# A change to a kernel

A Trainium2 kernel in raw Bass. Each change is traced through the code before it is run; then its result is given, and at the end why.

## The inputs

From the reference program:

~~~python
D_MODEL = 1024
BATCH = 1
SEQ = 256
DEPTH = 2
HEAD_DIM = 64
N_HEAD_SLOTS = D_MODEL // HEAD_DIM
MIX_WIDTH = N_HEAD_SLOTS * HEAD_DIM
HEADS_PER_MIXER = N_HEAD_SLOTS // 2
KV_HEADS = 2
GROUP = HEADS_PER_MIXER // KV_HEADS
HQ = HEADS_PER_MIXER * HEAD_DIM
KVW = KV_HEADS * HEAD_DIM
Q_BLOCK = 128
NSA_CMP_LEN = 32
NSA_CMP_STRIDE = 16
NSA_SEL_LEN = 64
NSA_SEL_TOP = 8
NSA_WINDOW = 512
NSA_FORCE = 1e4
SWA_WINDOW = 128
MOBA_BLOCK = 256
MOBA_TOP = 3
MOBA_Q_CHUNK = 32
REL_BUCKETS = 32
REL_MAX_DIST = 128
D_FF = ((8 * D_MODEL // 3 + 255) // 256) * 256
RMS_EPS = 1e-6
NEG = -1e30
AB_WIDTH = HQ + 6 * KVW + 3 * HEADS_PER_MIXER + HQ + 2 * KVW
CD_WIDTH = HQ + 2 * KVW + 3 * HQ
N_EVEN = (DEPTH + 1) // 2
N_ODD = DEPTH // 2
DEPTH_2 = 1
MIX_WIDTH_2 = D_MODEL
D_CONV = MIX_WIDTH_2 // 2
D_SSM = MIX_WIDTH_2 - D_CONV
CONV_HEAD_DIM = 64
CONV_HEADS = D_CONV // CONV_HEAD_DIM
CONV_WIDTH = 3
SSM_GROUP_CH = 16
SSM_GROUPS = D_SSM // SSM_GROUP_CH
SSM_STATE = 64
N_MOD = 9
def setup_inputs(seed=0):
    out = dict(first_inputs(seed))
    for name, value in second_inputs(seed + 1).items():
        if name != "x":
            out[name + "_2"] = value
    return out
def setup_inputs(seed=0):
    import zlib
    import numpy as np
    out = dict(_drawn_inputs(seed))
    spreads = {}
    factors = {'swa_sinks': 8.0,
     'b_mod_2': 3.171,
     'ffn1_norm_2': 8.0,
     'mix_norm_2': 3.829,
     'lambda_re_2': 64.0,
     'lambda_im_2': 29.6,
     'log_dt_2': 40.12,
     'ssm_b_re_2': 42.832,
     'ssm_b_im_2': 39.384,
     'ssm_c_re_2': 44.232,
     'ssm_c_im_2': 34.904,
     'glu_b_2': 56.613,
     'out_norm_conv_2': 35.513,
     'out_norm_ssm_2': 32.341,
     'ffn2_norm_2': 8.0}
    for name, (base, spread) in spreads.items():
        noise = np.random.default_rng([zlib.crc32(name.encode()), seed]).standard_normal(out[name].shape)
        drawn = base * np.exp(spread * noise) if base else spread * noise
        out[name] = __import__('jax').numpy.asarray(drawn.astype(out[name].dtype))
    for name, factor in factors.items():
        out[name] = (out[name] * factor).astype(out[name].dtype)
    return out
~~~

## The kernel

This version passes the check below. Parts that the changes do not touch are left out, as marked.

~~~python
import math
from contextlib import ExitStack
import numpy as np
import concourse.bass as bass
from concourse import mybir
NEG = -1e30
RAW, HL, AHEAD = 5, 6, 4
COLS, HALF = 2048, 1024
WORK0, NWORK = 4, 4
# ... lines 10 to 16 stand in the diff
    return [("flip", 128), ("ohA", 384), ("ohB", 384)]
def offsets(items):
# ... lines 19 to 23 left out
def stream_plan():
    def mods(first, n):
        return [("mod", 2 * first + i, COLS) for i in range(2 * n)]
    def ws(name, n):
        return [("w", (name, i), COLS) for i in range(n)]
# ... lines 29 to 35 left out
    def weave(main, extra):
        out, e = [], list(extra)
        for i, x in enumerate(main):
            out.append(x)
            want = (i + 1) * len(extra) // len(main)
            while len(extra) - len(e) < want:
# ... lines 42 to 48 stand in the diff
    plan += weave(ffn("f1"), mods(24, 8))
    plan += weave(ffn("f2"), mods(32, 8))
    plan += ws("in2", 8) + ws("glu", 1) + ws("o2", 4)
    plan += weave(ffn("f3"), mods(40, 2))
    return plan
class Prog:
# ... lines 55 to 61 left out
    def wait(self, eng, toks):
        best = {}
        for t in toks:
            if t is not None and t[1] > best.get(t[0], 0):
                best[t[0]] = t[1]
        for s, v in best.items():
            if self.seen[eng].get(s, 0) < v:
                self.seen[eng][s] = v
                self.q[eng].append(("w", s, v))
    def do(self, eng, fn, after=(), inc=True):
        self.wait(eng, after)
        self.q[eng].append(("i", fn, self.sem[eng] if inc else None, 1))
# ... lines 74 to 77 left out
    def prev(self, eng):
        return (eng, self.n[eng]) if self.n[eng] else None
    def all(self):
        return [self.prev(e) for e in ("pe", "act", "dve", "pool")]
    def dma(self, eng, out, in_, name, after=()):
        if name not in self.dsem:
            self.dsem[name] = self.ctx.enter_context(self.nc.semaphore("d_" + name))
            self.dn[name] = 0
        self.wait(eng, after)
        self.q[eng].append(("i", lambda e: e.dma_start(out, in_), self.dsem[name], 16))
        self.dn[name] += 16
        return ("d_" + name, self.dn[name])
    def play(self, name, e):
        for it in self.q[name]:
# ... lines 92 to 94 left out
            else:
                r = it[1](e)
                if it[2] is not None:
                    r.then_inc(it[2], it[3])
class Ring:
    def __init__(self, items):
        self.items, self.free, self.n = items, [[] for _ in items], 0
    def take(self):
        i = self.n % len(self.items)
        self.n += 1
        return i, self.items[i], self.free[i]
    def give(self, i, *toks):
        self.free[i] = [t for t in toks]
def build(nc, xT, small, ssm, consts, firsts, WS, scratch, out):
    fp32 = mybir.dt.float32
    f32r = mybir.dt.float32r
    i32 = mybir.dt.int32
    A = mybir.AluOpType
    F = mybir.ActivationFunctionType
    X_AX = mybir.AxisListType.X
    so, sw = offsets(small_items())
    co, cw = offsets(const_items())
    plan = stream_plan()
    ctx = ExitStack()
    with ctx:
        P = Prog(nc, ctx)
        def sb(name, shape, dt=fp32):
            return ctx.enter_context(nc.sbuf_tensor(name, shape, dt))
        PS = ctx.enter_context(nc.psum_tensor("PS", [128, 8, 512], fp32))
        SM = sb("SM", [128, sw])
        CN = sb("CN", [128, cw])
        rawt = sb("raw", [128, RAW, COLS])
        HI = sb("HI", [128, HL, HALF], f32r)
        LO = sb("LO", [128, HL, HALF], f32r)
        X = sb("X", [128, 8, 256])
        TMP = sb("TMP", [128, 8, 256])
        SQ = sb("SQ", [128, 8, 256])
        HH = sb("HH", [128, 8, 256], f32r)
        HLo = sb("HLo", [128, 8, 256], f32r)
        ones = sb("ones", [128, 128])
        nones = sb("nones", [128, 128])
        MV = sb("MV", [128, 168])
        AV = sb("AV", [128, 8])
        GV = sb("GV", [128, 8])
# ... lines 139 to 145 left out
        SCW = 13312
        SC = sb("SC", [128, SCW])
        def S(n):
            o, w = so[n]
            return SM[:, o:o + w]
        def C(n):
            o, w = co[n]
            return CN[:, o:o + w]
        def pe(fn, *after, inc=True):
            return P.do("pe", fn, after, inc)
        def dve(fn, *after, chain=True):
            return P.do("dve", fn, after + ((P.prev("dve"),) if chain else ()))
        def act(fn, *after, chain=True):
            return P.do("act", fn, after + ((P.prev("act"),) if chain else ()))
        def pool(fn, *after, chain=True):
            return P.do("pool", fn, after + ((P.prev("pool"),) if chain else ()))
        def mm(o, l, r, start, stop, *after, inc=False):
            return pe(lambda e: e.matmul(o, l, r, start=start, stop=stop, skip_group_check=True), *after, inc=inc)
        def mm3(o, l, r, start, stop, *after, inc=False):
            mm(o, l[0], r[0], start, False, *after)
            mm(o, l[0], r[1], False, False)
            return mm(o, l[1], r[0], False, stop, inc=inc)
        def tt(o, a, b, op):
            return lambda e: e.tensor_tensor(o, a, b, op)
        def ts(o, a, s1, s2, o1, o2=None):
            if o2 is None:
                return lambda e: e.tensor_scalar(o, a, s1, None, o1)
            return lambda e: e.tensor_scalar(o, a, s1, s2, o1, o2)
        def stt(o, a, s, b, o1, o2):
            return lambda e: e.scalar_tensor_tensor(o, a, s, b, o1, o2)
        def fn(o, a, f, **k):
            return lambda e: e.activation(o, a, f, **k)
        work = Ring([PS[:, WORK0 + i, :] for i in range(NWORK)])
# ... lines 179 to 190 stand in the diff
        st = {"load": 0, "unit": 0, "w": 0}
        free = {}
# ... lines 193 to 196 left out
        where = {p[1]: i for i, p in enumerate(plan) if p[0] != "mod"}
        units = [(j, h) for j, p in enumerate(plan) for h in range(1 if p[0] == "raw" else 2)]
# ... lines 199 to 205 stand in the diff
                if j >= RAW and (j - RAW) not in free:
                    break
                ready[j] = P.dma("sp", rawt[:, j % RAW, :], WS[j], f"r{j % RAW}", free.get(j - RAW, ()))
                st["load"] += 1
        def gemv(j, half):
# ... lines 211 to 218 left out
            for k in range(4 * half, 4 * half + 4):
# ... lines 220 to 224 left out
                else:
                    t = dve(stt(o, w[:, k, :], vec[:, k:k + 1], o, A.mult, A.add), taken[j, k % 2], chain=False)
# ... lines 227 to 246 stand in the diff
                return False
# ... lines 248 to 263 left out
        def catch_up(n, ahead=0):
            while st["unit"] < min(n + 1 + ahead, len(units)):
                if not prepare(*units[st["unit"]]):
                    assert st["unit"] > n, (units[n], units[st["unit"]])
# ... lines 268 to 273 stand in the diff
            for _ in range(12):
# ... lines 275 to 288 stand in the diff
            j = where[key]
            if plan[j][0] == "raw":
                free[j] = [tok]
            else:
                hl_free[slot[j, half]] = [tok]
            load_more()
        def re2(w, pat, **k):
            return tuple(x.rearrange(pat, **k) for x in w)
        def at2(w, f):
            return tuple(f(x) for x in w)
        load_more()
        def stats(srcs, n, slot, toks):
            b, ps, bf = work.take()
            for k, s in enumerate(srcs):
                t = act(fn(SQ[:, k, :], s, F.Square), *toks[min(k, len(toks) - 1)],
                        *([P.prev("pe")] if k == 0 else []), chain=False)
# ... lines 305 to 332 stand in the diff
                    chain=False)
            return [t] * n
        def catch_up_mod(col):
# ... lines 336 to 341 stand in the diff
                b, ps, bf = work.take()
                for h in range(2):
                    half = (2 * pr + h) * 2 // nt
                    w, tw = weight(key, half)
# ... lines 346 to 353 left out
        def linear_tm(key, halves, parts_of):
            for half in halves:
                w, tw = weight(key, half)
                w = re2(w, "p (k n) -> p k n", k=8)
                for qt in range(2):
                    o, first, bf = parts_of(half, qt)
                    for k in range(8):
                        t = mm3(o, at2(H2[k], lambda x: x[:, qt * 128:qt * 128 + 128]),
                                at2(w, lambda x: x[:, k, :]), first and k == 0, k == 7, tw, *bf,
                                inc=(k == 7))
# ... lines 364 to 369 stand in the diff
                for k in range(8):
# ... lines 371 to 425 stand in the diff
                work.give(b, th)
                hi, hap, hf = hid.take()
# ... lines 428 to 430 left out
                pend.append((j, hi, hap, t2))
                if len(pend) > 2:
# ... lines 433 to 439 stand in the diff
        W0 = 8704
        sring = Ring([SC[:, W0 + i * 512:W0 + (i + 1) * 512] for i in range(3)])
# ... lines 442 to 448 stand in the diff
        CP = sqf[:, 1152:1392].rearrange("p (q n) -> p q n", q=2)
        CT = TMP[:, 0:4, :].rearrange("p a b -> p (a b)").rearrange("p (h n) -> p h n", h=8)
# ... lines 451 to 453 left out
        dt_, th, n_, r_, s1, c1, cs, sn = Wv[0:8]
        x1, x2, x3 = Wv[8:11]
        nr, ni, d1, d2, qr, qi = Wv[10:16]
        kint = sb("kint", [128, 16], i32)
        def put(eng, f, need=None):
            later.append(lambda: eng(f, t_s, P.prev(need) if need else None))
# ... lines 460 to 482 left out
        put(act, fn(s1, r_, F.Sin, scale=0.5), "dve")
# ... lines 484 to 500 left out
        put(dve, tt(d2, nr, S("lim"), A.mult))
        put(dve, tt(qi, qi, d2, A.subtract))
# ... lines 503 to 533 stand in the diff
            started.add(key)
            return mm(o, l, r, first, stop, *after, accfree[0], inc=inc)
        def o_ap(banks, pr, half, qt):
            return PS[half * 64:half * 64 + 64, banks + pr // 2, (pr % 2) * 256 + qt * 128:(pr % 2) * 256 + qt * 128 + 128]
        def dense(q0, ktile, vcol, bh, banks, tin, gate=None, sink=False, before=0, last=True):
# ... lines 539 to 605 left out
            return t2
# ... lines 607 to 612 stand in the diff
        def drain():
            t = None
            while line["a"]:
                x, f2, f3 = line["a"].pop(0)
                line["b"].append((f2(*x), f3))
                if len(line["b"]) > 1:
                    x, f3 = line["b"].pop(0)
                    t = f3(*x)
            while line["b"]:
                x, f3 = line["b"].pop(0)
                t = f3(*x)
            return t
        def evac_fm(dst0):
            def sink(pr, ps, t):
                d = FMT[:, dst0:dst0 + 2, :].rearrange("p a b -> p (a b)")
                return [act(fn(d, ps, F.Copy), t, chain=False)]
# ... lines 629 to 638 stand in the diff
            w, tw = weight(name, 0)
# ... lines 640 to 656 left out
        values_only(("ab", 7), 128)
        b, ps, bf = work.take()
# ... lines 659 to 698 stand in the diff
            b, ps, bf = work.take()
# ... lines 700 to 704 left out
            s3 = CP[:, qt, 0:8 * nk].rearrange("p (h k) -> p h k", h=8)
            t = dve(stt(s3, ps[:, 0:8 * nk].rearrange("p (h k) -> p h k", h=8), 0.125,
# ... lines 707 to 743 stand in the diff
        tk = modulate(24, 32, S("nw")[:, 16:24])
        t = ffn("f0", tk)
        add_normed(40, S("nw")[:, 24:32], t)
        started.clear()
        tk = modulate(48, 56, S("nw")[:, 32:40])
        for i in range(6):
            linear_fm(("cd", i), H2, tk, 8, 2, evac_fm(2 * i))
# ... lines 751 to 798 stand in the diff
        bar = P.all()
        TB = SC[:, 0:8192].rearrange("p (i c t) -> p i c t", i=16, c=2)
        TR, TI = TB[:, :, 0, :], TB[:, :, 1, :]
        BT = SC[:, 8192:9216].rearrange("p (c u s) -> p c u s", c=2, u=4)
        CRE, CIM = SC[:, 9216:9728], SC[:, 9728:10240]
        BB = SC[:, 10240:11264].rearrange("p (c n) -> p c n", c=2)
# ... lines 805 to 851 left out
        tk = modulate(72, 80, S("nw")[:, 48:56])
# ... lines 853 to 855 left out
        tk = modulate(96, 104, S("f1n"))
        t = ffn("f2", tk)
        add_gated(112, 0.5, t)
        tk = modulate(120, 128, S("mxn"))
# ... lines 860 to 865 left out
        bar = P.all()
# ... lines 867 to 903 left out
        def scan(i, vi, m, tv, tv2):
            ra = rr[:, i:i + 1].to_broadcast([128, 256])
            dve(lambda e: e.tensor_tensor_scan(m[1], ra, m[0], 0.0, A.mult, A.add), tv, tv2, chain=False)
# ... lines 907 to 918 stand in the diff
            ut, rows, col = i // 4, slice(32 * (i % 4), 32 * (i % 4) + 32), slice(i * 32, i * 32 + 32)
            oo = PS[rows, ut // 2, (ut % 2) * 256:(ut % 2) * 256 + 256]
# ... lines 921 to 938 left out
        for ph, sink in enumerate((sink_c, sink_v, sink_b)):
# ... lines 940 to 945 left out
        tg = []
# ... lines 947 to 960 left out
        for j in range(4):
            t = act(fn(SQR[:, j, :], GE[:, j, :], F.Copy), tg[j], *bar)
            t = dve(tt(SLR[:, j, :], GE[:, j, :], SQR[:, j, :].bitcast(fp32), A.subtract), t)
# ... lines 964 to 969 stand in the diff
            for j in range(4):
                dve(tt(src[:, j, :], src[:, j, :], r, A.mult), t, chain=False)
# ... lines 972 to 976 left out
        tk = modulate(144, 152, S("f2n"))
# ... lines 978 to 984 left out
        P.wait("sp", [t])
# ... lines 986 to 1003 left out
    fo, fw = offsets(first_items())
    out, first = np.zeros((128, cw), np.float32), np.zeros((128, fw), np.float32)
    def put(n, a):
        dst, o = (out, co[n][0]) if n in co else (first, fo[n][0])
        dst[:a.shape[0], o:o + a.shape[1]] = a
# ... lines 1009 to 1029 left out
def kernel(**inputs):
# ... lines 1031 to 1042 left out
    pairs = np.concatenate([np.r_[t * 64:t * 64 + 64, (t + 4) * 64:(t + 4) * 64 + 64] for t in range(4)])
    plan = stream_plan()
    WS = np.zeros((len(plan), 128, COLS), f32)
    mod_w = f["mod_w"].reshape(4, 1024, 3072)
    w2 = f["w_mod_2"][0]
    ab = f["w_in_ab"][0]
# ... lines 1049 to 1053 left out
    ff = {"f0": (f["ffn_w_in"][0][:, :2816], f["ffn_w_in"][0][:, 2816:], f["ffn_w_out"][0]),
          "f1": (f["ffn_w_in"][1][:, :2816], f["ffn_w_in"][1][:, 2816:], f["ffn_w_out"][1]),
# ... lines 1056 to 1062 stand in the diff
        if kind == "mod":
            a = mod_w[key // 12][:, (key % 12) * 256:(key % 12) * 256 + 256] if key < 48 \
                else w2[:, (key - 48) * 256:(key - 48) * 256 + 256]
            a = fm(a)
        elif key[0] in ("ab", "cd", "in2"):
            m, cs = {"ab": (ab, abc), "cd": (cd, cdc), "in2": (in2, i2c)}[key[0]]
            a = tiles(m[:, np.concatenate(cs)[key[1] * 256:key[1] * 256 + 256]])
        elif key[0] in ("abo", "cdo", "o2"):
            m = {"abo": abo, "cdo": cdo, "o2": f["w_out_2"][0]}[key[0]]
            a = tiles(m[:, key[1] * 256:key[1] * 256 + 256])
# ... lines 1073 to 1080 stand in the diff
            a = tiles(np.concatenate([g[:, c], u[:, c]], 1))
        else:
# ... lines 1083 to 1088 left out
    so, sw = offsets(small_items())
    small = np.zeros((128, sw), f32)
    def put(n, a):
        small[:a.shape[0], so[n][0]:so[n][0] + a.shape[1]] = a
# ... lines 1093 to 1105 left out
    put("ssmd", col(f["ssm_d_2"]))
    put("lre", st(f["lambda_re_2"]))
# ... lines 1108 to 1114 stand in the diff
                         block_diag(f["ssm_c_re_2"][0].transpose(0, 2, 1)),
                         block_diag(f["ssm_c_im_2"][0].transpose(0, 2, 1))], 1)
    consts, firsts = shape_constants()
# ... lines 1118 to 1122 left out
    scratch = nc.dram_tensor("scratch", [16, 384], dt, kind="Internal").ap()
# ... lines 1124 to 1128 left out
~~~

## The check

Each version is built for the chip and then run in the instruction-level simulator with its race detector on. The run must end, and the outputs must be finite and agree with the reference within bounds. A version can fail by a data race, a semaphore race, a deadlock, NaN or inf, wrong values, a read of memory that it has not written, or a refusal by the build. The simulator fills memory that was never written with NaN and refuses most reads of bytes that still belong to an earlier tile. The race detector takes semaphore waits and drains, with what follows from them, as order. Queue order serves between TensorE's matmuls and transposes, except in the row-tile case below; on another engine it does not order a compute instruction's write after an earlier compute instruction's read, whatever the distance. It also counts as data races, when nothing orders them, two engines on one PSUM bank and 32-partition quadrant, reads included; two matmuls from different row tiles of one tiling mode into one bank and quadrant; and two Pool instructions in which different Q7 cores both read or both write the same 16 partitions, the cores being counted from each operand's start partition. A wait on an engine's compute instruction covers its earlier compute instructions. Most reads of SBUF or PSUM bytes last written under another tensor's name are refused, padding included.

## Change 1, to the kernel above

~~~diff
--- before.py
+++ after.py
@@ -10,7 +10,7 @@
 def small_items():
     return [("c", 8), ("cond", 8), ("mb", 168), ("nw", 64), ("f1n", 8), ("mxn", 8), ("f2n", 8), ("fin", 8),
             ("conv", 12), ("glub", 4), ("onc", 4), ("ons", 4), ("ssmd", 4), ("lre", 16), ("lim", 16), ("ldt", 16),
-            ("sink", 8), ("pe", 32), ("tab", 16), ("gate", 192)]
+            ("sink", 8), ("pe", 16), ("tab", 16), ("gate", 192)]
 def const_items():
     return [("ident", 128), ("ntri", 128), ("smask", 384), ("cmask", 15)]
 def first_items():
@@ -42,7 +42,7 @@
                 out.append(e.pop(0))
         return out + e
     plan = mods(0, 4)
-    plan += ws("ab", 8) + [("raw", ("cmp", 0), COLS), ("raw", ("cmp", 1), COLS)]
+    plan += ws("ab", 8) + [("raw", ("cmp", 0), COLS)]
     plan += mods(4, 6) + ws("abo", 4)
     plan += weave(ffn("f0"), mods(10, 8))
     plan += ws("cd", 9) + mods(18, 6) + ws("cdo", 4)
@@ -179,12 +179,14 @@
         accfree = [None]
         t_c = P.dma("act", CN[:, :], consts, "cn")
         fo, fw = offsets(first_items())
-        t_f = P.dma("act", SC[:, 1024:1024 + fw], firsts, "fi")
+        t_f = P.dma("act", SC[:, 10752:10752 + fw], firsts, "fi")
         def FI(n):
-            return SC[:, 1024 + fo[n][0]:1024 + fo[n][0] + fo[n][1]]
+            return SC[:, 10752 + fo[n][0]:10752 + fo[n][0] + fo[n][1]]
         t_s = P.dma("act", SM[:, :], small, "sm")
         t_x = P.dma("act", X[:, :, :], xT, "x")
         t_on = pool(lambda e: e.memset(ones[:, :], 1.0))
+        eps = sb("eps", [128, 2])
+        t_eps = pool(lambda e: e.memset(eps[:, 0:1], 1e-6))
         t_no = pool(lambda e: e.memset(nones[:, :], -1.0))
         cact = sb("cact", [128, 8])
         t_cact = act(fn(cact[:, :], S("cond"), F.Silu), t_s)
@@ -199,7 +201,7 @@
         at_unit = {u: n for n, u in enumerate(units)}
         accring = Ring([ACC[:, 0], ACC[:, 1]])
         taken = {}
-        lagged = []
+        lagged, sums, calls = [], [], [0]
         def load_more():
             while st["load"] < len(plan):
                 j = st["load"]
@@ -227,20 +229,24 @@
                     taken[j, k % 2] = t
             if half == 1:
                 free[j] = [t]
-                lagged.append((m, i, a, t))
+                t = pool(tt(a[:, 0, :], a[:, 0, :], a[:, 1, :], A.add), t, chain=False)
+                lagged.append((m, i, a, t, calls[0]))
         def flush(n):
             for _ in range(min(n, len(lagged))):
-                m, i, a, t = lagged.pop(0)
+                if len(sums) == 1:
+                    settle()
+                m, i, a, t, _ = lagged.pop(0)
                 b, ps, bf = work.take()
                 for q in range(2):
-                    for h in range(2):
-                        t2 = mm(ps[:, q:q + 1], a[:, h, q * 128:(q + 1) * 128], ones[:, 0:1], q == 0 and h == 0,
-                                h == 1, t, t_on, *bf, inc=(q == 1 and h == 1))
+                    t2 = mm(ps[:, q:q + 1], a[:, 0, q * 128:(q + 1) * 128], ones[:, 0:1], q == 0, True,
+                            t, t_on, *bf, inc=(q == 1))
                 accring.give(i, t2)
-                o, _ = so["mb"]
-                t3 = dve(tt(MV[:, 2 * m:2 * m + 2], ps[:, 0:2], SM[:, o + 2 * m:o + 2 * m + 2], A.add), t2,
-                         chain=False)
-                work.give(b, t3)
+                sums.append((m, b, ps, t2, calls[0]))
+        def settle():
+            m, b, ps, t2, _ = sums.pop(0)
+            o, _ = so["mb"]
+            work.give(b, dve(tt(MV[:, 2 * m:2 * m + 2], ps[:, 0:2], SM[:, o + 2 * m:o + 2 * m + 2], A.add), t2,
+                             chain=False))
         def prepare(j, half):
             kind = plan[j][0]
             if j >= st["load"]:
@@ -268,6 +274,7 @@
                     break
                 st["unit"] += 1
         def spare():
+            tick()
             for _ in range(2):
                 if st["unit"] < len(units) and plan[units[st["unit"]][0]][0] == "mod":
                     catch_up(st["unit"] - 1, 1)
@@ -275,14 +282,19 @@
                 if later:
                     later.pop(0)()
         later = []
+        def tick():
+            calls[0] += 1
+            if sums and calls[0] - sums[0][4] > 1:
+                settle()
+            if lagged and calls[0] - lagged[0][4] > 1:
+                flush(1)
         def weight(key, half=0):
             j = where[key]
             if plan[j][0] == "raw":
                 catch_up(at_unit[j, 0])
                 return rawt[:, j % RAW, :], ready[j]
             catch_up(at_unit[j, half], AHEAD)
-            if len(lagged) == 2 or (lagged and lagged[0][3][1] + 8 < P.n["dve"]):
-                flush(1)
+            tick()
             s = slot[j, half] % HL
             return (HI[:, s, :], LO[:, s, :]), split[j, half]
         def done(key, half, tok):
@@ -305,28 +317,33 @@
                 t = mm(ps[:, 0:256], ones[:, :], SQ[:, k, :], k == 0, k == len(srcs) - 1, t, t_on, *bf,
                        inc=(k == len(srcs) - 1))
             r, m, q = RS[:, slot, :], RS[:, 2, :], RS[:, 3, :]
-            t = dve(ts(m, ps[:, 0:256], 1.0 / n, 1e-6, A.mult, A.add), t)
-            work.give(b, t)
-            t = act(fn(q, m, F.Ln), t)
+            t = act(fn(q, ps[:, 0:256], F.Ln, scale=1.0 / n, bias=eps[:, 0:1]), t, t_eps)
+            t2 = dve(ts(m, ps[:, 0:256], 1.0 / n, 1e-6, A.mult, A.add), t)
+            work.give(b, t2)
             t = act(fn(r, q, F.Exp, scale=-0.5), t)
-            dve(tt(q, r, r, A.mult), t)
-            dve(tt(q, q, m, A.mult))
-            dve(ts(q, q, -0.5, 1.5, A.mult, A.add))
-            return r, dve(tt(r, r, q, A.mult))
+            dve(stt(q, r, -0.5, m, A.mult, A.mult), t)
+            dve(tt(q, q, r, A.mult))
+            return r, dve(stt(r, q, 1.5, r, A.add, A.mult))
+        def preload(f):
+            act(fn(eps[:, 1:2], eps[:, 0:1], f), t_eps, chain=True)
         def modulate(sh, sc, gain):
             catch_up_mod(sc + 8)
             r, t = stats([X[:, k, :] for k in range(8)], 1024, 0, xt[0])
-            ta = dve(stt(AV[:, :], MV[:, sc:sc + 8], 1.0, gain, A.add, A.mult), t_s)
-            tk = []
-            for k in range(0, 8, 2):
-                rb = r.unsqueeze(1).to_broadcast([128, 2, 256])
-                dve(tt(TMP[:, k:k + 2, :], X[:, k:k + 2, :], rb, A.mult), P.prev("pe"), P.prev("act"),
-                    chain=(k == 0))
-                for q in (k, k + 1):
-                    t = dve(ts(TMP[:, q, :], TMP[:, q, :], AV[:, q:q + 1], MV[:, sh + q:sh + q + 1], A.mult, A.add),
-                            chain=(q == k))
-                tk += parts(k, TMP[:, k:k + 2, :], t)
+            ta = dve(stt(AV[:, :], MV[:, sc:sc + 8], 1.0, gain, A.add, A.mult), t_s, P.prev("act"))
+            tk, tl, late = [], [], None
+            for k in range(8):
+                t = dve(stt(TMP[:, k, :], X[:, k, :], AV[:, k:k + 1], r, A.mult, A.mult), P.prev("pe"), ta, t,
+                        P.prev("act") if k == 0 else None, P.prev("pool") if k == 0 else None, chain=False)
+                th = act(fn(HH[:, k, :], TMP[:, k, :], F.Identity, bias=MV[:, sh + k:sh + k + 1]), t,
+                         P.prev("pe") if k == 0 else None, chain=False)
+                tl.append((k, th))
+                if k:
+                    tk.append(low(*tl.pop(0), sh))
+            tk.append(low(*tl.pop(0), sh))
             return tk
+        def low(k, th, sh):
+            return dve(stt(HLo[:, k, :], TMP[:, k, :], MV[:, sh + k:sh + k + 1], HH[:, k, :].bitcast(fp32),
+                           A.add, A.subtract), th, chain=False)
         def parts(k, src, *after, n=2):
             t = act(fn(HH[:, k:k + n, :], src, F.Copy), *after, P.prev("pe"), chain=False)
             t = dve(tt(HLo[:, k:k + n, :], src, HH[:, k:k + n, :].bitcast(fp32), A.subtract), t, P.prev("pe"),
@@ -336,6 +353,8 @@
             last = max(i for i, p in enumerate(plan) if p[0] == "mod" and 2 * p[1] < col)
             catch_up(at_unit[last, 1])
             flush(2)
+            while sums:
+                settle()
         H2 = [(HH[:, k, :], HLo[:, k, :]) for k in range(8)]
         def linear_fm(key, src, tk, kt, nt, sink):
             for pr in range(nt // 2):
@@ -364,6 +383,7 @@
                 done(key, half, t)
             return t
         def linear_out(name, tk):
+            toks = []
             for n in range(8):
                 w, tw = weight((name, n // 2), n % 2)
                 w = re2(w, "p (k n) -> p k n", k=8)
@@ -371,55 +391,73 @@
                     last = mm3(acc_tile(n), at2(w, lambda x: x[:, k, :]), H2[k],
                                n % 2 == 0 and k == 0, k == 7, tw, tk[k], accfree[0], inc=(k == 7))
                 done((name, n // 2), n % 2, last)
-            return last
+                if n % 2:
+                    toks += [last] * 2
+            return toks
         def acc_tile(n):
             return PS[:, n // 2, (n % 2) * 256:(n % 2) * 256 + 256]
         xt = [[[t_x]]]
         def add_normed(gcol, gain, t):
             catch_up_mod(gcol + 8)
-            r, t2 = stats([acc_tile(k) for k in range(8)], 1024, 1, [[t]])
             tg = dve(tt(GV[:, :], MV[:, gcol:gcol + 8], gain, A.mult))
-            xt[0] = []
+            r, t2 = stats([acc_tile(k) for k in range(8)], 1024, 1, [[x] for x in t])
+            toks = [P.prev("act"), tg, P.prev("pe"), P.prev("pool")]
+            xs, odd = [None] * 8, None
             for k in range(8):
-                t = dve(stt(TMP[:, k, :], acc_tile(k), GV[:, k:k + 1], r, A.mult, A.mult), t2, P.prev("act"),
-                        tg, P.prev("pe"), chain=False)
+                t = dve(stt(TMP[:, k, :], acc_tile(k), GV[:, k:k + 1], r, A.mult, A.mult), t2, *toks, chain=False)
+                if k % 2 == 0:
+                    xs[k] = [pool(tt(X[:, k, :], X[:, k, :], TMP[:, k, :], A.add), t, chain=False)]
+                else:
+                    xs[k] = [dve(tt(X[:, k, :], X[:, k, :], TMP[:, k, :], A.add), t, chain=False)]
                 accfree[0] = t
-                xt[0].append([pool(tt(X[:, k, :], X[:, k, :], TMP[:, k, :], A.add), t, chain=False)])
-        def add_gated(gcol, f, t):
+            xt[0] = xs
+        def add_gated(gcol, f, ts_):
             catch_up_mod(gcol + 8)
             tg = dve(ts(GV[:, :], MV[:, gcol:gcol + 8], f, None, A.mult))
             xt[0] = []
             for k in range(8):
                 accfree[0] = dve(stt(X[:, k, :], acc_tile(k), GV[:, k:k + 1], X[:, k, :], A.mult, A.add),
-                                 t, P.prev("pe"), tg, chain=False)
+                                 ts_[k], tg, chain=False)
                 xt[0].append([accfree[0]])
         hid = Ring([(HDH[:, i, :], HDL[:, i, :]) for i in range(3)])
         hfr = Ring([HF[:, i, :] for i in range(2)])
         sil = Ring([SIL[:, i, :] for i in range(2)])
         def ffn(tag, tk):
-            pend = []
+            preload(F.Silu)
+            pend, toks = [], []
             last = [None]
             def down(j, hi, hap, ht):
                 key = (tag, "dn", j // 2)
                 w, tw = weight(key, j % 2)
                 for n in range(8):
                     last[0] = mm3(acc_tile(n), at2(w, lambda x: x[:, n * 128:(n + 1) * 128]), hap,
-                                  j == 0 and n % 2 == 0, j == 21, tw, ht, accfree[0], inc=(n == 7))
+                                  j == 0 and n % 2 == 0, j == 21, tw, ht, accfree[0], inc=(n % 2 == 1))
+                    if j == 21 and n % 2:
+                        toks.extend([last[0]] * 2)
                 hid.give(hi, last[0])
                 done(key, j % 2, last[0])
             for j in range(22):
                 key = (tag, "in", j)
                 b, ps, bf = work.take()
-                for g in range(2):
-                    w, tw = weight(key, g)
+                w2 = [weight(key, 0)]
+                if j == 0:
+                    w2.append(weight(key, 1))
+                order = [(g, k) for k in range(8) for g in range(2)] if j == 0 else \
+                    [(g, k) for g in range(2) for k in range(8)]
+                for g, k in order:
+                    if len(w2) == g:
+                        w2.append(weight(key, 1))
+                    w, tw = w2[g]
                     w = re2(w, "p (k n) -> p k n", k=8)
-                    for k in range(8):
-                        t = mm3(ps[:, g * 256:(g + 1) * 256], at2(w, lambda x: x[:, k, :]), H2[k],
-                                g == 0 and k == 0, k == 7, tw, tk[k], *bf, inc=(k == 7))
-                    done(key, g, t)
+                    t = mm3(ps[:, g * 256:(g + 1) * 256], at2(w, lambda x: x[:, k, :]), H2[k],
+                            g == 0 and k == 0, k == 7, tw, tk[k], *bf, inc=(k == 7))
+                    if k == 7:
+                        done(key, g, t)
                 catch_up(st["unit"] - 1, 1)
                 si, sap, sf = sil.take()
                 tg = act(fn(sap, ps[:, 0:256], F.Silu), t, *sf, chain=False)
+                if j == 21:
+                    preload(F.Ln)
                 fi, fap, ff = hfr.take()
                 th = dve(tt(fap, sap, ps[:, 256:512], A.mult), tg, *ff, chain=False)
                 sil.give(si, th)
@@ -433,7 +471,7 @@
                     down(*pend.pop(0))
             while pend:
                 down(*pend.pop(0))
-            return last[0]
+            return toks
         FMT = SC[:, 0:13 * 256].rearrange("p (t n) -> p t n", t=13)
         VT = SC[:, 3328:3328 + 1280].rearrange("p (q n) -> p q n", q=2)
         BI = SC[:, 4608:4608 + 4096].rearrange("p (h n) -> p h n", h=16)
@@ -442,7 +480,7 @@
         pring = Ring([SC[:, W0 + 1536 + i * 512:W0 + 2048 + i * 512] for i in range(3)])
         nring = Ring([SC[:, W0 + 3072 + i * 32:W0 + 3104 + i * 32] for i in range(4)])
         sqf = SQ[:, :, :].rearrange("p a b -> p (a b)")
-        ZC = sqf[:, 0:960].rearrange("p (s l n) -> p s l n", s=2, l=32)
+        ZC = sqf[:, 0:960].rearrange("p (s j g n) -> p s j g n", s=2, j=16, g=2)
         KC = sqf[:, 960:975]
         VC = sqf[:, 976:1104]
         GT = sqf[:, 1104:1152]
@@ -503,31 +541,30 @@
         put(dve, tt(qr, qr, d1, A.mult))
         put(dve, tt(qi, qi, d1, A.mult))
         tab = S("tab")
-        b, ps, bf = work.take()
-        t = mm(ps[0:8, 0:384], tab[0:33, 0:8], FI("ohA")[0:33, :], True, True, t_s, t_c, t_f, inc=True)
-        t = act(fn(SC[0:8, 0:384], ps[0:8, 0:384], F.Copy), t)
-        work.give(b, t)
-        b, ps, bf = work.take()
-        t2 = mm(ps[0:8, 0:384], tab[0:33, 8:16], FI("ohB")[0:33, :], True, True, inc=True)
-        t2 = act(fn(SC[0:8, 384:768], ps[0:8, 0:384], F.Copy), t2)
-        work.give(b, t2)
-        td = P.dma("pool", scratch[0:8, :], SC[0:8, 0:384], "sca", [t, t2])
-        td2 = P.dma("pool", scratch[8:16, :], SC[0:8, 384:768], "scb", [t, t2])
-        skew = bass.AP(scratch.tensor, 0, [[1, 128], [384, 16], [1, 256]])
-        BR = TMP[:, :, :].rearrange("p a b -> p (a b)")
-        tb = []
-        for hh in range(2):
+        td = []
+        for q, oh in enumerate(("ohA", "ohB")):
+            b, ps, bf = work.take()
+            t = mm(ps[0:8, 0:384], tab[0:33, 8 * q:8 * q + 8], FI(oh)[0:33, :], True, True, t_s, t_c, t_f, inc=True)
+            vb = SC[0:8, 11648 + 384 * q:12032 + 384 * q]
+            t = act(fn(vb, ps[0:8, 0:384], F.Copy), t)
+            work.give(b, t)
+            td.append(P.dma("pool", scratch[8 * q:8 * q + 8, :], vb, f"sc{q}", [t]))
+        BR = SC[:, 8704:10752]
+        def skewed(hh, *after):
             skh = bass.AP(scratch.tensor, hh * 8 * 384, [[1, 128], [384, 8], [1, 256]])
-            t = P.dma("pool", TMP[:, :, :], skh, "scr", [td, td2] + tb[-1:])
+            return P.dma("pool", BR.rearrange("p (h n) -> p h n", h=8), skh, "scr", td + list(after))
+        t_skew = [skewed(0)]
+        def flip(hh):
             for c in range(4):
                 b, ps, bf = work.take()
-                t2 = mm(ps[:, :], FI("flip"), BR[:, c * 512:(c + 1) * 512], True, True, t, *bf, inc=True)
-                tb.append(act(fn(SC[:, 4608 + (hh * 4 + c) * 512:4608 + (hh * 4 + c + 1) * 512], ps, F.Copy), t2))
-                work.give(b, tb[-1])
-            tb.append(t2)
-        t_bias = P.prev("act")
+                t2 = mm(ps[:, :], FI("flip"), BR[:, c * 512:(c + 1) * 512], True, True, t_skew[0], *bf, inc=True)
+                o = 4608 + (hh * 4 + c) * 512
+                work.give(b, act(fn(SC[:, o:o + 512], ps, F.Copy), t2))
+            if hh == 0:
+                t_skew[0] = skewed(1, t2)
         started = set()
         line = {"a": [], "b": []}
+        between = []
         def pv(o, pr, g, l, r, stop, *after, inc=False, banks=0):
             key = (banks + pr // 2, g)
             first = key not in started
@@ -607,6 +644,8 @@
         def step(first, second, third):
             line["a"].append((first(), second, third))
             spare()
+            for f in between:
+                f()
             if len(line["b"]) > 1:
                 x, f3 = line["b"].pop(0)
                 return f3(*x)
@@ -629,10 +668,21 @@
             return sink
         tk = modulate(0, 8, S("nw")[:, 0:8])
         t_gate = [None]
-        FM_FREE = P.all()
-        P.wait("act", FM_FREE + [td, td2])
-        for i in range(6):
-            linear_fm(("ab", i), H2, tk, 8, 2, evac_fm(2 * i))
+        t_h = [pool(lambda e, k=k: e.tensor_scalar(TMP[:, k, :], TMP[:, k, :], MV[:, k:k + 1], None, A.add), tk[k],
+                    chain=False) for k in range(8)][-1]
+        DUP = SC[:, 11904:12928].rearrange("p (s g n) -> p s g n", s=2, g=2)
+        td_dup = []
+        for n, i in enumerate((4, 5, 0, 1, 2, 3)):
+            linear_fm(("ab", n), H2, tk, 8, 2, evac_fm(2 * i))
+            if n == 0:
+                for hp in range(2):
+                    for g in range(2):
+                        td_dup.append(P.dma("act", DUP[hp * 64:hp * 64 + 64, :, g, :],
+                                            FMT[g * 64:g * 64 + 64, 8:10, :], f"dup{2 * hp + g}",
+                                            [P.prev("act"), *td]))
+            if n in (2, 4):
+                flip(n // 2 - 1)
+        t_bias = P.prev("act")
         wg = S("gate").rearrange("p (k n) -> p k n", k=8)
         def keys_values(name, dst):
             b, ps, bf = work.take()
@@ -659,40 +709,39 @@
         for qt in range(2):
             for k in range(8):
                 t = mm(ps[:, qt * 24:qt * 24 + 24], TMP[:, k, qt * 128:qt * 128 + 128], wg[:, k, :],
-                       qt == 0 and k == 0, k == 7, *bf, inc=(qt == 1 and k == 7))
+                       qt == 0 and k == 0, k == 7, t_h, *bf, inc=(qt == 1 and k == 7))
         t2 = act(fn(GT, ps[:, 0:48], F.Exp, scale=-1.0), t)
         work.give(b, t2)
         dve(ts(GT, GT, 1.0, None, A.add), t2)
         t_gate[0] = dve(lambda e: e.reciprocal(GT, GT))
         t_fm = P.prev("act")
         dense(0, 10, 0, 0, 0, [t_fm], gate=1, last=False)
-        for s in range(2):
-            src = FMT[:, 8 + s, :]
-            win = bass.AP(src.tensor, src.offset, [list(src.ap[0]), [1, 32], [16, 15]])
-            pe_b = S("pe").unsqueeze(2).to_broadcast([128, 32, 15])
-            t_z = dve(tt(ZC[:, s], win, pe_b, A.add), t_fm)
+        pe2 = S("pe").unsqueeze(2).unsqueeze(3).to_broadcast([128, 16, 2, 15])
+        for hp in range(2):
+            rows = slice(hp * 64, hp * 64 + 64)
+            for s in range(2):
+                src = DUP[rows, s, 0, :]
+                win = bass.AP(src.tensor, src.offset + hp, [list(src.ap[0]), [2, 16], [256, 2], [16, 15]])
+                t_z = dve(tt(ZC[rows, s], win, pe2[rows], A.add), *td_dup)
         w, tw = weight(("cmp", 0))
-        w = w.rearrange("p (l e) -> p l e", l=32)
+        w = w.rearrange("p (s j e) -> p s j e", s=2, j=16)
         b, ps, bf = work.take()
         for g in range(2):
             hs = slice(g * 64, g * 64 + 64)
-            for l in range(32):
-                t = mm(ps[hs, 0:15], w[hs, l, :], ZC[hs, 0, l, :], l == 0, l == 31, tw, t_z, *bf,
-                       inc=(l == 31))
-        done(("cmp", 0), 0, t)
-        w, tw = weight(("cmp", 1))
-        w = w.rearrange("p (l e) -> p l e", l=32)
+            for j in range(16):
+                t = mm(ps[hs, 0:15], w[:, 0, j, :], ZC[:, 0, j, g, :], j == 0, j == 15, tw, t_z, *bf,
+                       inc=(j == 15))
         t_kc = act(fn(KC, ps[:, 0:15], F.Copy), t)
         work.give(b, t_kc)
         b, ps, bf = work.take()
         for g in range(2):
-            hs = slice(g * 64, g * 64 + 64)
-            for l in range(32):
-                t = mm(ps[0:15, g * 64:g * 64 + 64], ZC[hs, 1, l, :], w[hs, l, :], g == 0 and l == 0, l == 31,
-                       tw, *bf, *([P.prev("pe")] if g == 1 and l == 0 else []), inc=(l == 31))
-        done(("cmp", 1), 0, t)
+            for j in range(16):
+                t = mm(ps[0:15, g * 64:g * 64 + 64], ZC[:, 1, j, g, :], w[:, 1, j, :], g == 0 and j == 0, j == 15,
+                       *bf, inc=(j == 15))
+        done(("cmp", 0), 0, t)
         t_vc = act(fn(VC[0:15, :], ps[0:15, 0:128], F.Copy), t)
         work.give(b, t_vc)
+        cp = []
         for qt in range(2):
             nk = 7 if qt == 0 else 15
             bo = 159 if qt == 0 else 31
@@ -707,37 +756,47 @@
                         BI[:, 0:8, bo:bo + 16 * (nk - 1) + 1:16], A.mult, A.add), t, t_bias)
             work.give(b, t)
             ni, nn, nf = nring.take()
-            m, sm, gg = nn[:, 0:8], nn[:, 8:16], nn[:, 16:24]
+            m = nn[:, 0:8]
             dve(lambda e, m=m, s3=s3: e.tensor_reduce(m, s3, X_AX, A.max), *nf)
             t = dve(tt(s3, s3, m.unsqueeze(2).to_broadcast([128, 8, nk]), A.subtract))
             t = act(fn(CP[:, qt, 0:8 * nk], CP[:, qt, 0:8 * nk], F.Exp), t)
-            dve(lambda e, sm=sm, s3=s3: e.tensor_reduce(sm, s3, X_AX, A.add), t)
-            dve(lambda e, gg=gg, sm=sm: e.reciprocal(gg, sm))
-            gv = GT.rearrange("p (q h c) -> p q h c", q=2, c=3)[:, qt, :, 0]
-            dve(tt(gg, gg, gv, A.mult))
-            if qt == 0:
-                dve(tt(s3, s3, C("cmask")[:, 0:nk].unsqueeze(1).to_broadcast([128, 8, nk]), A.mult))
-            t = dve(tt(s3, s3, gg.unsqueeze(2).to_broadcast([128, 8, nk]), A.mult))
-            nring.give(ni, t)
-            for hh in range(2):
-                b, ps, bf = work.take()
-                for i in range(4):
-                    h = hh * 4 + i
-                    tp = pe(lambda e, o=ps[0:nk, i * 128:(i + 1) * 128], a=s3[:, h, :]:
-                            e.transpose(o, a, C("ident")), t, *bf, inc=(i == 3))
-                tc = act(fn(CT[0:nk, hh * 4:hh * 4 + 4, :].rearrange("p a b -> p (a b)"), ps[0:nk, :], F.Copy), tp,
-                         P.prev("pe"))
-                work.give(b, tc)
-            for h in range(8):
-                g = h // 4
-                t = pv(o_ap(0, h % 4, g, qt), h % 4, g, VC[0:nk, g * 64:g * 64 + 64], CT[0:nk, h, :], False,
-                       tc, t_vc, inc=(h == 7))
+            cp.append((qt, nk, s3, ni, nn, t))
+        def compressed_values():
+            tl = []
+            for qt, nk, s3, ni, nn, t in cp:
+                sm, gg = nn[:, 8:16], nn[:, 16:24]
+                dve(lambda e, sm=sm, s3=s3: e.tensor_reduce(sm, s3, X_AX, A.add), t)
+                dve(lambda e, gg=gg, sm=sm: e.reciprocal(gg, sm))
+                gv = GT.rearrange("p (q h c) -> p q h c", q=2, c=3)[:, qt, :, 0]
+                dve(tt(gg, gg, gv, A.mult))
+                if qt == 0:
+                    dve(tt(s3, s3, C("cmask")[:, 0:nk].unsqueeze(1).to_broadcast([128, 8, nk]), A.mult))
+                t = dve(tt(s3, s3, gg.unsqueeze(2).to_broadcast([128, 8, nk]), A.mult))
+                nring.give(ni, t)
+                tl.append(t)
+            for qt, nk, s3, ni, nn, _ in cp:
+                CT = TMP[:, 4 * qt:4 * qt + 4, :].rearrange("p a b -> p (a b)").rearrange("p (h n) -> p h n", h=8)
+                for hh in range(2):
+                    b, ps, bf = work.take()
+                    for i in range(4):
+                        tp = pe(lambda e, o=ps[0:nk, i * 128:(i + 1) * 128], a=s3[:, hh * 4 + i, :]:
+                                e.transpose(o, a, C("ident")), tl[qt], *bf, inc=(i == 3))
+                    tc = act(fn(CT[0:nk, hh * 4:hh * 4 + 4, :].rearrange("p a b -> p (a b)"), ps[0:nk, :], F.Copy),
+                             tp, P.prev("pe"), chain=False)
+                    work.give(b, tc)
+                    for h in range(4 * hh, 4 * hh + 4):
+                        pv(o_ap(0, h % 4, hh, qt), h % 4, hh, VC[0:nk, hh * 64:hh * 64 + 64], CT[0:nk, h, :],
+                           False, tc, t_vc, inc=(h % 4 == 3))
         dense(0, 11, 128, 0, 0, [t_fm], gate=2)
+        compressed_values()
         dense(4, 12, 256, 8, 2, [t_fm], sink=True)
+        to = []
+        for i in range(2):
+            to += parts(2 * i, PS[:, i, :].rearrange("p (a b) -> p a b", a=2), P.prev("pe"))
         t = drain()
-        to = []
-        for i in range(4):
+        for i in range(2, 4):
             to += parts(2 * i, PS[:, i, :].rearrange("p (a b) -> p a b", a=2), t)
+        preload(F.Ln)
         accfree[0] = to[-1]
         t = linear_out("abo", to)
         add_normed(16, S("nw")[:, 8:16], t)
@@ -751,48 +810,61 @@
         for i in range(2):
             values_only(("cd", 6 + i), 128 + 256 * i)
         t_fm = keys_values(("cd", 8), 0)
-        dense(0, 12, 0, 0, 0, [t_fm])
-        drain()
-        fr = P.all()
-        for g4 in range(2):
-            zm = SC[:, 4608:6144].rearrange("p (h n) -> p h n", h=4)
-            zf = SC[:, 4608:6144]
-            af = SC[:, 6144:7680]
-            lf = SC[:, 7680:9216]
-            l3 = lf.rearrange("p (h n) -> p h n", h=4)
-            for i in range(4):
-                h = g4 * 4 + i
-                hs = slice((h % 2) * 64, (h % 2) * 64 + 64)
-                q, kk = FMT[hs, 4 + h // 2, :], FMT[hs, 8 + h // 2, :]
+        zf, af, lf = SC[:, 11904:12672], SC[:, 6656:7424], SC[:, 7424:8192]
+        zm, a3, l3 = [x.rearrange("p (h n) -> p h n", h=2) for x in (zf, af, lf)]
+        fr = [[]]
+        def stick_scores(g):
+            for i in range(2):
+                hs = slice(i * 64, i * 64 + 64)
+                q, kk = FMT[hs, 4 + g, :], FMT[hs, 8 + g, :]
                 b, ps, bf = work.take()
                 mm(ps[:, 0:256], kk[:, 0:128], q, True, True, t_fm, *bf)
                 t = mm(ps[:, 256:384], kk[:, 128:256], q[:, 128:256], False, True, inc=True)
-                t = dve(stt(zm[:, i, :], ps[:, 0:384], 0.125, C("smask"), A.mult, A.add), t, *fr, chain=False)
+                t = dve(stt(zm[:, i, :], ps[:, 0:384], 0.125, C("smask"), A.mult, A.add), t, *fr[0], chain=False)
                 work.give(b, t)
-            act(fn(af, zf, F.Abs), t)
+            act(fn(af, zf, F.Abs), t, *fr[0], chain=False)
             act(fn(af, af, F.Exp, scale=-1.0))
-            t = act(fn(af, af, F.Ln, bias=1.0))
-            t = dve(stt(lf, zf, 0.0, af, A.max, A.add), t)
-            for i in range(4):
+            fr[0] = [act(fn(af, af, F.Ln, bias=1.0))]
+        def stick_sums(g):
+            t = dve(stt(lf, zf, 0.0, af, A.max, A.add), *fr[0])
+            for i in range(2):
                 b, ps, bf = work.take()
                 mm(ps[:, 0:256], C("ntri"), l3[:, i, 0:256], True, False, t, *bf)
                 mm(ps[:, 128:256], nones[:, :], l3[:, i, 256:384], False, True)
                 tc = mm(ps[:, 256:384], C("ntri"), l3[:, i, 256:384], False, True, inc=True)
-                t2 = dve(tt(zm[:, i, :], zm[:, i, :], ps[:, 0:384], A.add), tc, chain=False)
+                t2 = dve(tt(zm[:, i, :], zm[:, i, :], ps[:, 0:384], A.add), tc)
                 work.give(b, t2)
-            t = act(fn(af, zf, F.Exp), t2)
-            for i in range(4):
-                h = g4 * 4 + i
-                a3 = af.rearrange("p (h n) -> p h n", h=4)
+            fr[0] = [act(fn(af, zf, F.Exp), t2)]
+        def stick_values(g):
+            for i in range(2):
+                h = 2 * g + i
                 vv = [VT[:, kt, 128 + h * 64:128 + h * 64 + 64] for kt in range(2)]
-                pv(o_ap(2, h // 2, h % 2, 0), h // 2, h % 2, vv[0], a3[:, i, 0:128], True, t, banks=2)
-                pv(o_ap(2, h // 2, h % 2, 1), h // 2, h % 2, vv[0], a3[:, i, 128:256], False, t, banks=2)
-                tp = pv(o_ap(2, h // 2, h % 2, 1), h // 2, h % 2, vv[1], a3[:, i, 256:384], True, t, inc=True,
-                        banks=2)
-            fr = [tp, t]
+                pv(o_ap(2, g, i, 0), g, i, vv[0], a3[:, i, 0:128], True, *fr[0], banks=2)
+                pv(o_ap(2, g, i, 1), g, i, vv[0], a3[:, i, 128:256], False, banks=2)
+                t = pv(o_ap(2, g, i, 1), g, i, vv[1], a3[:, i, 256:384], True, inc=True, banks=2)
+            fr[0] = fr[0] + [t]
+            return t
+        stage = [(f, g) for g in range(4) for f in (stick_scores, stick_sums, stick_values)]
+        def stick(n):
+            t = None
+            for _ in range(min(n, len(stage))):
+                f, g = stage.pop(0)
+                t = f(g)
+            return t
+        between.append(lambda: stick(1))
+        dense(0, 12, 0, 0, 0, [t_fm])
+        between.clear()
+        stick(1)
+        t = drain()
         to = []
-        for i in range(4):
-            to += parts(2 * i, PS[:, i, :].rearrange("p (a b) -> p a b", a=2), tp)
+        for i in range(2):
+            to += parts(2 * i, PS[:, i, :].rearrange("p (a b) -> p a b", a=2), t)
+        while stage:
+            t = stick(1)
+            spare()
+        for i in range(2, 4):
+            to += parts(2 * i, PS[:, i, :].rearrange("p (a b) -> p a b", a=2), t)
+        preload(F.Ln)
         accfree[0] = to[-1]
         t = linear_out("cdo", to)
         add_normed(64, S("nw")[:, 40:48], t)
@@ -907,12 +979,12 @@
             t2 = dve(lambda e: e.tensor_tensor_scan(m[3], ra, m[2], 0.0, A.mult, A.add), tv2, chain=False)
             xi, x, xf = xring.take()
             xs = [x[:, q * 256:(q + 1) * 256] for q in range(4)]
-            pool(tt(xs[0], TR[:, i, :], m[1], A.mult), t2, *xf, *bar, chain=False)
-            ta = pool(tt(xs[1], TI[:, i, :], m[3], A.mult), t2, chain=False)
+            tx = dve(tt(xs[0], TR[:, i, :], m[1], A.mult), t2, *xf, *bar, chain=False)
+            ta = pool(tt(xs[1], TI[:, i, :], m[3], A.mult), t2, *xf, *bar, chain=False)
             dve(tt(xs[2], TR[:, i, :], m[3], A.mult), t2, *xf, chain=False)
             tb_ = dve(tt(xs[3], TI[:, i, :], m[1], A.mult), t2, chain=False)
             vring.give(vi, ta, tb_)
-            pool(tt(xs[0], xs[0], xs[1], A.subtract), ta, chain=False)
+            pool(tt(xs[0], xs[0], xs[1], A.subtract), ta, tx, chain=False)
             t = pool(tt(xs[2], xs[2], xs[3], A.add), tb_, chain=False)
             return i, xi, xs, t
         def emit(i, xi, xs, t):
@@ -964,6 +1036,7 @@
             r.append(t)
         linear_fm(("glu", 0), [(SQR[:, k, :], SLR[:, k, :]) for k in range(4)], r, 4, 4, sink_g)
         t_mix = P.prev("dve")
+        preload(F.Ln)
         tm = []
         for q, (src, gain) in enumerate(((CY, S("onc")), (Y, S("ons")))):
             r, t = stats([src[:, j, :] for j in range(4)], 512, q, [[t_mix]])
@@ -1056,7 +1129,7 @@
           "f2": (f["ffn1_w_gate_2"][0], f["ffn1_w_up_2"][0], f["ffn1_w_down_2"][0]),
           "f3": (f["ffn2_w_gate_2"][0], f["ffn2_w_up_2"][0], f["ffn2_w_down_2"][0])}
     r = np.r_
-    abc = [pairs, 1304 + pairs, r[512:640, 640:768, 768:896, 1024:1152], r[1816:1944, 896:1024, 1152:1280, 1944:2072]]
+    abc = [r[512:640, 640:768, 768:896, 1024:1152], pairs, 1304 + pairs, r[1816:1944, 896:1024, 1152:1280, 1944:2072]]
     cdc = [pairs, r[768:1280], r[1280:1792], r[1792:2304], r[512:640, 640:768]]
     i2c = [r[1536:2048], r[512:1024], r[1024:1536], r[0:512]]
     for j, (kind, key, n) in enumerate(plan):
@@ -1073,8 +1146,8 @@
         elif key[0] == "glu":
             a = tiles(f["glu_w_2"][0])
         elif key[0] == "cmp":
-            s = f[("nsa_cmp_wk", "nsa_cmp_wv")[key[1]]][0].transpose(1, 0, 2).reshape(64, 2048)
-            a = np.concatenate([s, s])
+            s = np.stack([f["nsa_cmp_wk"][0], f["nsa_cmp_wv"][0]]).reshape(2, 16, 2, 64, 64)
+            a = s.transpose(2, 3, 0, 1, 4).reshape(128, 2048)
         elif key[1] == "in":
             g, u, _ = ff[key[0]]
             c = slice(key[2] * 128, key[2] * 128 + 128)
@@ -1108,7 +1181,7 @@
     put("lim", st(f["lambda_im_2"]))
     put("ldt", st(np.repeat(f["log_dt_2"].reshape(32), 64)))
     put("sink", np.broadcast_to(f["swa_sinks"].reshape(1, 8), (128, 8)))
-    put("pe", np.concatenate([f["nsa_cmp_pe"][0].T] * 2))
+    put("pe", f["nsa_cmp_pe"][0].reshape(16, 128).T)
     put("tab", np.concatenate([f["rel_table"], np.ones((1, 16), f32)]))
     put("gate", fm(ab[:, 1280:1304]))
     bc = np.concatenate([block_diag(f["ssm_b_re_2"][0]), block_diag(f["ssm_b_im_2"][0]),
~~~

### Trace

1. Hunks in order.
- `pe` shrinks to 16 columns; the plan has one `cmp` raw tile.
- `firsts` moves to SC 10752; `eps` is added.
- `gemv` ends with a Pool add. `flush` pushes a taken PSUM bank to `sums`, and `settle` reads it later. `tick` counts calls.
- `stats`, `modulate`, `linear_out`, `add_normed`, `add_gated` and `ffn` are changed; `low` and `preload` are added.
- `ZC` gets a new shape. The bias build uses SC 8704 to 12416, and `flip` takes four work banks.
- `between` and `DUP` are added; `ab` is reordered; `cmp` matmuls use K=128.
- `compressed_values` is deferred, with CT in all of TMP.
- The stick part is staged through `between`.
- The scan moves one product to Vector. Host packing follows.

2. SC layout. `firsts` has 128+384+384 = 896 columns, 10752 to 11648. `vb` covers 11648 to 12416, DUP 11904 to 12928, and SCW is 13312. DUP overlaps both `vb`, and its DMAs wait on `*td`. BR is 8704 to 10752; the second skew load waits on `t2` of the last flip matmul, whose wait covers the earlier three. FMT ends at 3328 and VT at 4608, so dropping `FM_FREE` exposes no overlap with `firsts`.

3. Compression. ZC holds 2\*16\*2\*15 = 960 elements. The window reaches hp+2\*15+16\*14 = 255 at most. Row hp\*64+d with index j means l = 2j+hp, and the host reshape `(2, 16, 2, 64, 64)` transposed by (2,3,0,1,4) puts hp,d on partitions and s,j,e free. `pe` reshaped (16,128).T matches. The K=128 matmuls share all rows, and the outputs of the two groups use separate partition halves for the keys and separate column halves for the values. This agrees.

4. Norms. The Ln with scale 1/n and bias 1e-6 matches m. The refinement is (-0.5·r·m·r+1.5)·r, as before. `low` recomputes TMP+shift-HH after `th`. The in-place Pool add for the gates waits on `tk[k]`, which follows `th`. `t_h` is the last Pool token and covers the eight.

5. The deferred sums. Previously `flush` took a bank, and `work.give(b, t3)` came in the same call. Now `sums.append((m, b, ps, t2, calls[0]))` leaves bank b taken. `Ring.take` is printed whole: it returns `self.n % len(self.items)` with whatever `free` holds and never checks that the bank was given back. NWORK is 4. Question: can four takes happen before `settle`? `settle` comes at the next flush, or at a tick when `calls[0] - sums[0][4] > 1`, or in `catch_up_mod`.

6. During the flips: `modulate(0, 8, ...)` ran `catch_up_mod`, which drains `sums`. The units of ab 0 to 5 are 16 to 27, so ahead 4 ends at unit 31, before any further mod. `flip` meets no open sum. This place closes.

7. The next mods. Plan indices: mods 0 to 7, ab 8 to 15, cmp 16, mods 17 to 28. `load_more` stops unless j-5 is in `free`. With ab all split, j = 20 loads; j = 21 needs `free[16]`, which only `done(("cmp", 0), 0, t)` sets. So at most mods 17 to 20 run through `dense(0, 10, ...)`, and mods 21 to 28, eight of them, remain for `dense(0, 11, ...)`.

8. Rate. `spare` ticks once, then prepares two units, so one mod per step. In `dense(0, 11)` the mods of steps 1 to 8 are lagged at those ticks. `calls[0] - lagged[0][4] > 1` flushes the mod of step 1 at step 3, of step 6 at step 8, of step 8 at step 10. Each flush settles the previous sum and opens its own. A sum is therefore open after every step from 3 to 11.

9. How many steps has one dense? Lines 539 to 605 are left out. A score bank is 512 wide and a second query tile has 256 keys, so two heads per bank there, and four heads per bank for the 128 keys of the first query tile, suggests six. The staged stick code supports this: `between` runs one of 12 stages per step, one more follows, and a `while stage:` loop is kept for a remainder, which needs fewer than 11 steps. So at the end of `dense(0, 11)` a sum is most probably open, that of step 4, mod 15 by number, MV columns 30 and 31.

10. What follows is `compressed_values()`, with no `weight` and no `spare` inside. It takes work banks for qt 0 and 1 and hh 0 and 1: four consecutive takes, which cover all four banks. One is the bank of the open sum. Its `bf` is the older free list, so nothing protects the sum. The transpose writes `ps[0:nk, i * 128:(i + 1) * 128]`, including columns 0 and 1 on rows 0 to 6 or 0 to 14. The sum's matmul was earlier on TensorE, and matmuls complete in program order, so its result is overwritten.

11. The settle is queued only in the first steps of `dense(4, 12, ...)`. Its wait is the old `t2`. It reads gated probabilities in place of the mod product on those rows. Is the read also a race? PE waits on `tc` before the `pv` matmuls, and a score matmul follows. If a Vector operation of `first()` waits on that score before `spare`, the settle is ordered after both the transpose and the ScalarE read, which leaves wrong data without a race. That line is left out.

12. MV 30 and 31 belong to the shift vector of `modulate(24, 32, ...)`. `catch_up_mod` there finds the sum already settled and does not recompute it. Up to 30 channels of the first FFN input get a wrong shift, finite.

13. Other places. In `stick_sums`, `lf` is rewritten by Vector after `tc`-type waits; `zf` and `af` wait on `fr[0]`. `af` at 6656 starts at BI head 8, while the cd dense uses heads 0 to 7. CT for qt 1 now uses TMP 4 to 7; whether a ring from left-out lines 451 to 453 lives there cannot be read. The scan's `tx` is passed to the Pool subtraction, and both first writers wait on `*xf`.

14. Weighing. The strongest finding is the PSUM bank of an unsettled sum reused by the four takes of `compressed_values`. It holds for any dense of 3 to 11 steps, on every schedule. The forecast is wrong modulation values, with a data race as the second possibility if the hidden score stage does not order Vector after TensorE.

Verdict before the run: it gives wrong values (chance of passing: 36 in 100).

### Result

The version failed with a data race.

~~~text
PsumBankConflict: PSUM bank conflict (core 0): DVE READ(PS) and the earlier PE WRITE(PS) both use PSUM bank 7, partitions 0-31, and nothing orders them: the earlier instruction is PE instruction #530 and engine DVE is only synchronized with PE instructions through #526.
Prior Instruction I-7571 :  PE Matmult out=[dt.float32@PS_set+3968:[[4096, 128], [1, 128]]] in=[dt.float32@CN_set:[[655, 128], [1, 128]], dt.float32@SC_set+9600:[[13312, 128], [1, 128]]] start_tensor_calc=True stop_tensor_calc=True is_transpose=True tile_size=(128, 128) tile_position=(0, 0)  update:S[s_pe]++1
Current Instruction I-3305 : DVE TensorTensor out=[dt.float32@MV_set+18:[[168, 128], [1, 2]]] in=[dt.float32@PS_set+3584:[[4096, 128], [1, 2]], dt.float32@SM_set+34:[[588, 128], [1, 2]]] op=AluOpType.add  update:S[s_dve]++1
~~~

## Trying a fix

The reader, Vector I-3305, writes MV+18 from PS+3584 and SM+34: `settle` for m = 9, columns 0 and 1 of bank 7. The earlier writer, TensorE #530, transposes SC+9600 (`sring` slot 1) into PS+3968, the same bank at column 384. Vector was synchronized only through #526. So the bank was retaken before it was read, likely inside a dense call: step 5 posed the question, but step 10 named another place. `sums.append(...)` ended the give that `flush` made in the same call, and `Ring.take` hands over one of four banks whatever is open. A repair must queue `settle` before the bank is taken again and pass its token on. A hook in `take` covers dense, `compressed_values` and the stick stages alike; a shorter limit in `tick` would not.

~~~diff
--- before.py
+++ after.py
@@ -100,7 +100,10 @@
     def __init__(self, items):
         self.items, self.free, self.n = items, [[] for _ in items], 0
+        self.claim = None
     def take(self):
         i = self.n % len(self.items)
         self.n += 1
+        if self.claim is not None:
+            self.claim(i)
         return i, self.items[i], self.free[i]
     def give(self, i, *toks):
@@ -248,4 +251,8 @@
             work.give(b, dve(tt(MV[:, 2 * m:2 * m + 2], ps[:, 0:2], SM[:, o + 2 * m:o + 2 * m + 2], A.add), t2,
                              chain=False))
+        def claim(i):
+            while sums and sums[0][1] == i:
+                settle()
+        work.claim = claim
         def prepare(j, half):
             kind = plan[j][0]
~~~

A take that reaches the bank of an open sum first queues its Vector read, and `free[i]` then holds that token, so the next TensorE write waits for it. The added wait points only to work already queued, which leaves no cycle. The four takes of `compressed_values` are covered too. The risk is a fault that this one hid: the staged stick part, TMP 4 to 7, or a left-out line that keeps a bank across a step. Chance of passing: 77 in 100.

The patched version passed the check.

The run confirms that queuing the Vector read before the bank is handed out removes the race; it passed the check but was not run on a chip. The patch cures the fault and keeps the deferral except where the ring comes round first, since `settle` is then queued earlier. That `claim` also guards `compressed_values` and the stick stages follows from the code; no run tested those places alone. The placement inside a dense call rests on left-out lines. The message gives only the number #526, and Vector may have reached it through a wait on a TensorE instruction later than the `t2` of the sum.

## Why change 1 failed

The deciding rule comes from the code: a slot of `work` is free only after `give`, and `Ring.take` does not ask. The check and the PSUM page of the Trainium skill supply the bank × quadrant rule. Before the change, `flush` queued the Vector read and gave its token in one call, so the next owner's `*bf` waited on that read.

A chip would be harmed: unordered TensorE write and Vector read can collide, and the transposes likely overwrite columns 0 and 1 first (not run on a chip).

The trace in hindsight. Step 5 found the mechanism, but step 8 counted only ticks: "A sum is therefore open after every step from 3 to 11". It never counted ring takes inside the dense steps, though `tick()` in `spare` parks a bank and dense work follows before the next tick. The first collision is likely there, in `dense(0, 10, ...)`; step 7 had placed mods 17 to 20 (m = 8 to 11) in that call and then moved on to `dense(0, 11, ...)`.

Step 11 made the verdict turn on a possible hidden Vector wait. The printed `settle` waits only on the old `t2`, and nothing printed ties it to the bank's new owner; accidental order should not have outranked a race. Step 14 ranked them the wrong way round.

The reuse in `compressed_values` named in step 10 is the same fault at another place; no run shows it.

To carry over. When a change defers the read and the give of a rotating buffer, check whether `take` consults `give`, and count every take between the two, the ordinary ones of the loop included. If the slot can come round, the late reader's old token orders nothing against the new writer.
